# A change to a kernel

A Trainium2 kernel in raw Bass. Each change is traced through the code before it is run; then its result is given, and at the end why.

## The inputs

From the reference program:

~~~python
D_MODEL = 1024
BATCH = 1
SEQ = 256
DEPTH = 2
HEAD_DIM = 64
CHUNK = 64
FOX_HEADS = 4
FOX_BLOCK = 128
GLA_HEADS = 4
GLA_LOWRANK = 16
GLA_TAU = 16.0
RET_HEADS = 4
ROPE_THETA = 10000.0
SSD_HEADS = 8
SSD_GROUPS = 2
SSD_STATE = 64
SSD_CONV = 4
SSD_INNER = SSD_HEADS * HEAD_DIM
SSD_CONV_CH = SSD_INNER + 2 * SSD_GROUPS * SSD_STATE
FOX_W = FOX_HEADS * HEAD_DIM
GLA_W = GLA_HEADS * HEAD_DIM
RET_W = RET_HEADS * HEAD_DIM
N_BRANCH = 4
FFN_HIDDEN = ((8 * D_MODEL + 3 * 256 - 1) // (3 * 256)) * 256
NORM_EPS = 1e-6
IN_SPLITS = (FOX_W, FOX_W, FOX_W, FOX_HEADS,
             GLA_W, GLA_W, GLA_W, GLA_LOWRANK, GLA_W,
             RET_W, RET_W, RET_W, RET_W,
             SSD_INNER, SSD_CONV_CH, SSD_HEADS,
             N_BRANCH * D_MODEL)
N_IN = sum(IN_SPLITS)
GRID_W = 64
CTX_LEN = 256
N_MIXERS = 4
N_MOD = 9
D_FF = 2816
EPS = 1e-6
ROPE_BASE = 10000.0
ROPE_DIM = 64
Q_BLOCK = 128
NEG_INF = -1e30
MLA_HEADS = 8
MLA_Q_RANK = 512
MLA_KV_RANK = 256
NA_KH = 8
def setup_inputs(seed=0):
    out = dict(first_inputs(seed))
    for name, value in second_inputs(seed + 1).items():
        if name != "x":
            out[name + "_2"] = value
    return out
def setup_inputs(seed=0):
    import zlib
    import numpy as np
    out = dict(_drawn_inputs(seed))
    spreads = {}
    factors = {'ln2': 3.012,
     'fox_qn': 8.0,
     'fox_kn': 8.0,
     'gla_b': 2.96,
     'gla_norm': 5.442,
     'ret_norm': 6.031,
     'ssd_conv_b': 6.034,
     'ssd_norm': 3.913,
     'ctx_2': 3.469,
     'mod_b_2': 4.761,
     'norm_g_2': 8.0,
     'final_norm_g_2': 2.799,
     'mla_q_norm_2': 8.0,
     'mla_kv_norm_2': 8.0,
     'mla_w_uq_2': 3.53,
     'swa_sink_2': 8.0}
    for name, (base, spread) in spreads.items():
        noise = np.random.default_rng([zlib.crc32(name.encode()), seed]).standard_normal(out[name].shape)
        drawn = base * np.exp(spread * noise) if base else spread * noise
        out[name] = jnp.asarray(drawn.astype(out[name].dtype))
    for name, factor in factors.items():
        out[name] = (out[name] * factor).astype(out[name].dtype)
    return out
~~~

## The kernel

This version passes the check below. Parts that the changes do not touch are left out, as marked.

~~~python
from contextlib import ExitStack, contextmanager
import numpy as np
import concourse.bass as bass
from concourse import mybir
F32 = mybir.dt.float32
F32R = mybir.dt.float32r
I32 = mybir.dt.int32
ALU = mybir.AluOpType
ACT = mybir.ActivationFunctionType
AX_X = mybir.AxisListType.X
P = 128
D = 1024
KT = D // P
SEQ = 256
TT = SEQ // P
CTX = 256
BOTH = SEQ + CTX
DEPTH = 2
# ... lines 19 to 23 left out
FF = 2816
FT = FF // P
# ... lines 26 to 28 left out
MOD_T = N_MOD * KT
# ... lines 30 to 32 left out
MLA_SCALE = float((128 + 64) ** -0.5)
SWA_SCALE = 0.125
# ... lines 35 to 38 left out
FF_PARTS = ((0, 8), (8, 15), (15, FT))
# ... lines 40 to 45 left out
OPEN = {"proj": 3, "ffi": 3, "down": 3, "qkv": 3, "gate": 0, "wo": 1, "mlao": 1, "swao": 1}
# ... lines 47 to 115 left out
    for tag, lots_, is_split in order:
# ... lines 117 to 124 left out
LOTS, RAW, SPLIT = stage_table()
# ... lines 126 to 132 left out
    def made(self, sem, key, inc=1):
        self.count[sem] = self.count.get(sem, 0) + inc
        assert (sem, key) not in self.event, (sem, key)
# ... lines 136 to 138 left out
def build(nc, old, x_in, ctx_in, pos_in, const_in, const1_in, par_in, w_proj, w_gate, w_up, w_out, ffn_in1, ffn_out1,
          mod_w, c_in, ffn_in2, ffn_out2, w_down, w_uq, w_ukv, w_mla_o, w_qkv, w_swa_o, out):
    plan = Plan(old)
    with ExitStack() as ctx:
# ... lines 143 to 147 left out
        def mark(name, key, inc=1):
            plan.made(name, key, inc)
            return sem(name), inc
        def done(name, key):
            if old is not None and (name, key) in old.alias:
                name, key = "free", old.alias[name, key]
            if name == "free":
                name = f"bank{bank_index.get(key, 0)}_free"
            return sem(name), plan.value(name, key)
# ... lines 157 to 163 left out
        def bank_free(key):
            b = ring["n"] % RING
            ring["n"] += 1
            plan.banks[key] = b
            name = f"bank{b}_free"
            before = plan.count.get(name, 0)
            plan.made(name, key)
            return sem(name), before
        def bank_of(key):
            return psum[:, bank_index.get(key, 0), :]
        def freed(key, name=None, event=None):
            assert key not in plan.taken, key
            plan.taken.add(key)
            if name:
                plan.alias[name, event] = key
            return sem(f"bank{bank_index.get(key, 0)}_free"), 1
# ... lines 180 to 186 left out
        psum = ctx.enter_context(nc.psum_tensor("psum", [P, 8, 512], F32))[:, :, :]
# ... lines 188 to 190 left out
        X = sb("X", [P, KT, BOTH])
        h_at = place["at"]
        HHI = sb("HHI", [P, KT, BOTH], F32R)
        b1_at = place["at"]
        HLO = sb("HLO", [P, KT, BOTH], F32R)
# ... lines 196 to 206 left out
        R = sb("R", [P, BOTH])
        const = sb("const", [P, N_CONST])
        par = sb("par", [P, N_PAR])
        MODS = sb("MODS", [P, DEPTH, MOD_T, 2])
        NAS = sb("NAS", [P, DEPTH, 3 * KT, 2])
# ... lines 212 to 230 left out
        def carve(parts, start=0):
            views, at = {}, start
            for name, *shape in parts:
                size = int(np.prod(shape))
                v = arena[:, at:at + size]
                if len(shape) == 2:
                    v = v.rearrange("p (a b) -> p a b", a=shape[0])
                elif len(shape) == 3:
                    v = v.rearrange("p (a b c) -> p a b c", a=shape[0], b=shape[1])
                views[name] = v
                at += size
            assert at <= ARENA, at
            views["end"] = at
            return views
# ... lines 245 to 257 left out
        d1 = carve([("XDT", TT, 512), ("CZ", 2, SEQ), ("CB", 2, CAUSAL),
                    ("L", SSD_HEADS, CAUSAL), ("OD", 4, SEQ), ("OQ", 4, SEQ)], m1["end"])
        d2 = carve([("DX", 1, SEQ), ("DA", 1, SEQ), ("DL", 1, SEQ), ("CS", 1, SEQ), ("NCS", 1, SEQ), ("AE", 1, 1)],
                   small["end"])
# ... lines 262 to 267 stand in the diff
        T1, SQ1 = (carve([("b", KT, SEQ)], at)["b"] for at in (m1["end"], m1["end"] + 6144))
        T2, SQA = (carve([("b", KT, BOTH)], at)["b"] for at in (0, KT * BOTH))
        mg = carve([("tmp", 4, 512)], m1["end"] + 8192)["tmp"]
        def first(tag):
            return tag[0] in ("n1", "n2")
        def h_of(tag):
# ... lines 274 to 279 stand in the diff
                    ("VM", 4, 1024), ("CQ", 6, BOTH), ("PTX", 4, SEQ), ("PTC", 2, SEQ), ("NM", 1, 8), ("RS", 1, 8), ("RC", 1, 8)])
        n = MLA_H * BOTH + 4 * BOTH + 4 * SEQ
        b2.update({k: v for k, v in carve([("SQ2", 6, BOTH)], n).items() if k != "end"})
        n += MLA_H * BOTH + BOTH + 5 * SEQ
        b2.update({k: v for k, v in carve([("RM", 2, BOTH)], n).items() if k != "end"})
# ... lines 285 to 311 left out
        def lo_ready(tag, k):
            return sem("weights_lo"), SPLIT_AT[tag, k] + 1
        def lot_done(tag, k):
            return done("filled", ("lot", tag, k))
        def lot_event(ins, tag, k):
            ins.then_inc(*mark("filled", ("lot", tag, k)))
# ... lines 318 to 324 left out
        def split_blocks(tag, j, k, c):
            s = split_slot(tag, j)
            return tuple(w[:, s, 0:k * c].rearrange("p (k c) -> p k c", k=k) for w in (whi, wlo))
# ... lines 328 to 340 left out
        def _(sp):
# ... lines 342 to 348 left out
            def ffo(tag, w):
                stream(sp, tag, lambda j: w[j // 3][:, FF_PARTS[j % 3][0] * P:FF_PARTS[j % 3][1] * P],
                       lambda j: (FF_PARTS[j % 3][1] - FF_PARTS[j % 3][0]) * P)
            for l in range(DEPTH):
                stream(sp, f"proj{l}", tiles(w_proj[l]))
                if l == 0:
                    sp.dma_start(const1[:, :], const1_in).then_inc(*mark("const1_loaded", 0, 16))
                    sp.dma_start(CROW.rearrange("p s k -> p (s k)"), c_in.to_broadcast([P, 2 * D])).then_inc(*mark("c_loaded", 0, 16))
# ... lines 357 to 359 left out
                if l == DEPTH - 1:
                    sp.wait_ge(*done("merged_t", (l, KT - 1)))
                    sp.dma_start(X[:, :, SEQ:BOTH], ctx_in).then_inc(*mark("ctx_loaded", 0, 16))
# ... lines 363 to 368 left out
                    stream(sp, "down", tiles(w_down))
                    stream(sp, "uq", tiles(w_uq))
                    stream(sp, "ukv", tiles(w_ukv))
                    stream(sp, "mlao", tiles(w_mla_o))
                else:
                    stream(sp, "qkv", tiles(w_qkv))
# ... lines 375 to 377 left out
            sp.wait_ge(*done("normed", ("final", KT - 1)))
# ... lines 379 to 384 left out
        def _(pe):
            ident, ones, heads64 = cst("ident"), cst("ones"), cst("heads64")
            mm = pe.matmul
            def head_row(heads, h, n):
                return cst("ident", heads)[:, h:h + 1].to_broadcast([heads, n])
            def norm_sum(tag, n):
# ... lines 391 to 396 stand in the diff
                return mm(out_, w[1], a[0], start=False, stop=stop)
            def open_wide(tag, keys, widths, h, ready):
                for j, key in enumerate(keys):
                    pe.wait_ge(*lo_ready(tag, j))
                    pe.wait_ge(*bank_free(key))
                for c in range(KT):
                    pe.wait_ge(*ready(c))
                    for j, (key, n) in enumerate(zip(keys, widths)):
                        w = split_blocks(tag, j, KT, P)
                        last = mm3(bank_of(key)[:, 0:n], (w[0][:, c, :], w[1][:, c, :]), (h[0][:, c, 0:n], h[1][:, c, 0:n]),
# ... lines 407 to 412 stand in the diff
                return last
            def dense_lot(tag, k, n, h):
                pe.wait_ge(*lo_ready(tag, k))
                w = split_blocks(tag, k, KT, P)
                pe.wait_ge(*bank_free((tag, k)))
                lot_event(tile3(bank_of((tag, k)), w, h, n), tag, k)
            def dense(tag, n, h, ready):
                first = OPEN[tag.rstrip("0123456789")]
# ... lines 421 to 430 stand in the diff
                        pe.wait_ge(*done("hidden", (tag, b - 1)))
                    w = split_blocks(tag_out, k, b - a, P)
                    tkey = (tag, "o", k // 3)
                    if k % 3 == 0:
                        pe.wait_ge(*bank_free(tkey))
                    bank = bank_of(tkey)
                    for c in range(a, b):
# ... lines 438 to 443 stand in the diff
                    if part == 0:
                        pe.wait_ge(*bank_free(keys + (tt,)))
                    bank = bank_of(keys + (tt,))
# ... lines 447 to 451 left out
            def project(l):
                tag, h = f"proj{l}", h_of(("n1", l))
                open_wide(tag, [("p", l, name) for name in PROJ_LOTS[:OPEN["proj"]]], [SEQ] * OPEN["proj"], h, lambda c: done("h_ready", (("n1", l), c)))
                for j, name in enumerate(PROJ_LOTS):
# ... lines 456 to 458 left out
                    pe.wait_ge(*lo_ready(tag, j))
                    if "." in name:
                        last = values3(("p", l, name[:2]), tag, j, int(name[3]), TT, h)
                    else:
                        key = ("p", l, name)
                        pe.wait_ge(*bank_free(key))
                        last = tile3(bank_of(key), split_blocks(tag, j, KT, P), h, SEQ)
                    lot_event(last, tag, j)
            def head_sums(key, src, wait, n=512):
                pe.wait_ge(*done(*wait))
                pe.wait_ge(*bank_free(key))
                bank = bank_of(key)
                mm(bank[:, 0:n], heads64, flat(src), start=True, stop=True).then_inc(*mark("filled", key))
            def fox_pe(l, j):
# ... lines 473 to 476 left out
                if FOX_SCORES <= j < FOX_SCORES + HEADS:
# ... lines 478 to 481 left out
                    for qt in range(TT):
                        nk, q = P * (qt + 1), slice(qt * P, qt * P + P)
                        pe.wait_ge(*bank_free(("fs", l, h, qt)))
# ... lines 485 to 605 left out
            def ssd_pe(l):
# ... lines 607 to 625 left out
                for g in range(2):
                    pe.wait_ge(*bank_free(("cb", l, g)))
# ... lines 628 to 632 left out
                for h in range(SSD_HEADS):
                    pe.wait_ge(*bank_free(("sg", l, h)))
# ... lines 635 to 640 left out
                pe.wait_ge(*bank_free(("yss", l)))
# ... lines 642 to 646 left out
            def merge_pe(l):
# ... lines 648 to 651 left out
                for b in range(10 * KT):
# ... lines 653 to 656 left out
                    half = int(c >= 4)
                    key = ("up", l, m, half)
                    if c in (0, 4):
                        pe.wait_ge(*bank_free(key))
# ... lines 661 to 667 left out
                    elif b % 8 == 7:
                        lot_event(last, tag, j)
                dense(f"wo{l}", SEQ, h_of(("n1", l)), lambda c: done("merged", (l, c)))
            def turned(key, event, src):
                pe.wait_ge(*done(*event))
# ... lines 673 to 679 stand in the diff
                    bank = bank_of(("mss", part))
                    for k in range(a, b):
                        last = mm(bank, ones, b2["SQ2"][:, k, :], start=(k == a), stop=(k == b - 1))
# ... lines 683 to 685 left out
                for j in range(6):
                    pe.wait_ge(*loaded("uq", j))
                    w = raw_blocks("uq", j, 8, P)
                    for t in range(2):
                        key = ("uq", 2 * j + t)
                        pe.wait_ge(*bank_free(key))
# ... lines 692 to 696 left out
                for j in range(2):
                    pe.wait_ge(*loaded("ukv", j))
                    w = raw_blocks("ukv", j, 8, P)
                    for t in range(4):
                        key = ("kn", 4 * j + t)
                        pe.wait_ge(*bank_free(key))
# ... lines 703 to 708 left out
                for half in range(2):
                    pe.wait_ge(*loaded("ukv", 2 + half))
                    w = raw_blocks("ukv", 2 + half, 2, 512)
                    for kt in range(4):
                        key = ("mv", kt, half)
                        pe.wait_ge(*bank_free(key))
# ... lines 715 to 722 left out
                def scores(h):
                    p, i = slice(HD * (h % 2), HD * (h % 2) + HD), h // 2
                    KA, KR = b2["KA"][p, 0, :], b2["KR"][p, 0, :]
                    for qt in range(4):
                        pe.wait_ge(*bank_free(("ms", h, qt)))
# ... lines 728 to 740 left out
                def transposes(h):
                    for qt in range(4):
                        nk = 4 if qt < 2 else 2
                        pe.wait_ge(*done("mla_p", (h, qt)))
                        pe.wait_ge(*bank_free(("mt", h, qt)))
# ... lines 746 to 749 left out
                def attend(h):
                    pe.wait_ge(*done("mla_pt", (h, 3)))
                    pe.wait_ge(*bank_free(("mo", h)))
# ... lines 753 to 759 left out
                scores(0)
                for h in range(MLA_H):
                    transposes(h)
# ... lines 763 to 772 stand in the diff
                        last = tile3(bank_of(("sq", j)), split_blocks("qkv", j, KT, P), (HHI, HLO), SEQ)
                    else:
                        last = values3(("sv",), "qkv", j, j - 10, 4, (HHI, HLO))
                    lot_event(last, "qkv", j)
# ... lines 777 to 783 stand in the diff
                pe.wait_ge(*done("swa_kr", 1))
                def scores(t):
                    pe.wait_ge(*done("swa_qx", t))
                    for qt in range(2):
                        q = slice(qt * P, qt * P + P)
                        banks = []
                        for i in range(2):
                            pe.wait_ge(*bank_free(("ws", 2 * t + i, qt)))
# ... lines 792 to 803 left out
                def transposes(t):
                    for h in (2 * t, 2 * t + 1):
                        for qt in range(2):
                            pe.wait_ge(*done("swa_p", (h, qt)))
                            pe.wait_ge(*bank_free(("wt", h, qt)))
# ... lines 809 to 812 left out
                def attend(t):
                    pe.wait_ge(*bank_free(("wo2", t)))
# ... lines 815 to 835 left out
            for l in range(DEPTH):
                norm_sum(("n1", l), SEQ)
                project(l)
                gla_pe(l)
                ret_pe(l)
# ... lines 841 to 855 stand in the diff
            A = act.activation
            one, eps = cst("one"), cst("eps")
            def square(tag, n, t):
                A(sq_of(tag)[:, t, 0:n], X[:, t, 0:n], ACT.Square).then_inc(*mark("squares", (tag, t)))
            def split(tag, k):
                i = SPLIT_AT[tag, k]
                if i >= SLOTS:
                    act.wait_ge(*lot_done(*SPLIT[i - SLOTS]))
                act.wait_ge(*loaded(tag, k))
                A(whi[:, i % SLOTS, :], wring[:, raw_slot(tag, k), :], ACT.Copy).then_inc(sem("weights_hi"), 1)
            def split_ahead(tag, k):
                if ahead(tag, k):
# ... lines 868 to 881 stand in the diff
                out_ = flat(out_)
                A(out_, bank[:, 0:n], ACT.Ln, bias=eps, scale=1.0 / count).then_inc(*freed(bank_key))
                act.wait_ge(*done("free", bank_key))
                A(out_, out_, ACT.Exp, scale=-0.5).then_inc(*mark(name, key))
            def ffn(tag_in, tag_out, tag, n, norm, norm_n):
                hi, _, S_ = hid_of(tag)
                for j in range(FT):
                    k, slot = 2 * j + 1, j % 2
                    act.wait_ge(*lot_done(tag_in, k))
                    A(S_[:, slot, 0:n], bank_of((tag_in, k))[:, 0:n], ACT.Silu).then_inc(*freed((tag_in, k), "silu", (tag, j)))
                    split_ahead(tag_in, k - 1)
                    split_ahead(tag_in, k)
# ... lines 894 to 906 stand in the diff
                    if name in PROJ_ACT:
                        dst, key = PROJ_ACT[name], ("p", l, name)
                        act.wait_ge(*lot_done(tag, j))
# ... lines 910 to 924 left out
            def gate_step(l, before, part=None):
                for k in GATE_LOTS[before] if part is None else [GATE_LOTS[before][part]]:
                    act.wait_ge(*lot_done(f"gate{l}", k))
# ... lines 928 to 930 left out
            def softplus_parts(ax, src, name, key, wait):
# ... lines 932 to 934 left out
                A(ax, ax, ACT.Ln, bias=cst("one", ax.shape[0]), scale=1.0).then_inc(*mark(name, key))
            def fox_act(l, j):
                if j == FOX_SQUARES:
                    act.wait_ge(*done("fox_pj", (l, 3)))
                    A(t1["A0"], PJ[:, FQ:FQ + 4, :], ACT.Square).then_inc(*mark("fox_sq", l))
# ... lines 940 to 1032 left out
            def mla_act():
# ... lines 1034 to 1062 left out
                def exps(h):
                    for qt in range(4):
# ... lines 1065 to 1069 left out
                        ins = A(mla_pr(h, qt), bank[:, 0:nk], ACT.Exp, bias=b2["NM"][:, 0, i:i + 1],
                                scale=MLA_SCALE, accum_out=b2["RS"][:, 0, i:i + 1])
# ... lines 1072 to 1089 left out
            def swa_act():
# ... lines 1091 to 1100 left out
                def exps(t):
                    for h in (2 * t, 2 * t + 1):
                        for qt in range(2):
# ... lines 1104 to 1107 left out
                            A(b3["PR"][:, i, :], bank, ACT.Exp, bias=b3["NM"][:, 0, i:i + 1],
                                        scale=SWA_SCALE, accum_out=b3["RS"][:, 0, i:i + 1]).then_inc(*freed(("ws", h, qt), "swa_e", (h, qt)))
                            A(b3["ES"][:, 0, i:i + 1], prm("sink", 0)[:, h:h + 1], ACT.Exp,
                                   bias=b3["NM"][:, 0, i:i + 1]).then_inc(*mark("swa_es", (h, qt)))
                exps(0)
                exps(1)
                for t in range(8):
# ... lines 1115 to 1126 left out
                    A(HHI[:, t, 0:SEQ], bank[:, 0:SEQ], ACT.Copy).then_inc(*mark("swa_ohi", t))
            def norm_hi(tag, n, l=None, n3=None):
                hi, _, T = h_of(tag)
                for k in range(KT):
                    act.wait_ge(*done("normed", (tag, k)))
                    if l is None:
                        ins = A(hi[:, k, 0:n], T[:, k, 0:n], ACT.Copy)
                    else:
                        for s in range(n // SEQ):
                            w = slice(s * SEQ, s * SEQ + SEQ)
                            ins = A(hi[:, k, w], T[:, k, w], ACT.Identity, bias=MODS[:, l, 3 * n3 * KT + k, s:s + 1], scale=1.0)
                    ins.then_inc(*mark("h_hi", (tag, k)))
# ... lines 1139 to 1149 left out
            for l in range(DEPTH):
# ... lines 1151 to 1161 left out
                residual(f"wo{l}", ("n2", l), SEQ)
                rsqrt(R[:, 0:SEQ], ("ss", ("n2", l)), SEQ, D, "factor", ("n2", l))
                norm_hi(("n2", l), SEQ)
                if l:
                    act.wait_ge(*done("ctx_loaded", 0))
# ... lines 1167 to 1182 stand in the diff
        def _(dve):
            v = dve
            TTN, TS, STT = dve.tensor_tensor, dve.tensor_scalar, dve.scalar_tensor_tensor
            half, half8, quarter = cst("half"), cst("half8"), cst("quarter")
            ln = lambda ins: link(dve, "dve_step", ins)
            def angles():
                v.wait_ge(*done("pos_loaded", 0))
                T = [PJ[:, i, :] for i in range(4)]
# ... lines 1191 to 1204 left out
            def split(tag, k):
                v.wait_ge(*hi_ready(tag, k))
                i = split_slot(tag, k)
                TTN(wlo[:, i, :], wring[:, raw_slot(tag, k), :], whi[:, i, :].bitcast(F32), ALU.subtract).then_inc(sem("weights_lo"), 1)
                if (tag, k) in MOD_BEHIND:
                    mod_lot(*divmod(MOD_BEHIND[tag, k], MOD_T))
            def split_ahead(tag, k):
                if ahead(tag, k):
                    split(*ahead(tag, k))
            def mod_lot(l, t):
# ... lines 1215 to 1233 left out
                for i in both:
# ... lines 1235 to 1237 left out
                    elif c in (2, 8):
                        ins = TS(MODS[:, l, chunk, i], MODS[:, l, chunk, i], 0.5, None, ALU.mult)
                if c % 3 == 1 or c in (2, 8):
                    ln(ins)
            def add_square(tag, n, t):
# ... lines 1243 to 1248 stand in the diff
                    if n3 is None:
                        ins = STT(T[:, k, 0:n], X[:, k, 0:n], col(name, l, k), R[:, 0:n], ALU.mult, ALU.mult)
                    else:
                        for s in range(n // SEQ):
                            w = slice(s * SEQ, s * SEQ + SEQ)
                            ins = STT(T[:, k, w], X[:, k, w], NAS[:, l, n3 * KT + k, s:s + 1], R[:, w], ALU.mult, ALU.mult)
                    ins.then_inc(*mark("normed", (tag, k)))
                def rest(k):
                    v.wait_ge(*done("h_hi", (tag, k)))
                    if n3 is None:
                        ins = TTN(lo[:, k, 0:n], T[:, k, 0:n], hi[:, k, 0:n].bitcast(F32), ALU.subtract)
                    else:
                        for s in range(n // SEQ):
                            w = slice(s * SEQ, s * SEQ + SEQ)
                            ins = STT(lo[:, k, w], T[:, k, w], MODS[:, l, 3 * n3 * KT + k, s:s + 1], hi[:, k, w].bitcast(F32),
                                      ALU.add, ALU.subtract)
                    ins.then_inc(*mark("h_ready", (tag, k)))
                v.wait_ge(*done("factor", tag))
                for k in range(KT + 1):
                    if k < KT:
                        scaled(k)
                    if k >= 1 and tag != "final":
                        rest(k - 1)
            def project(l):
                tag = f"proj{l}"
                for j, name in enumerate(PROJ_LOTS):
                    key = ("p", l, name)
                    if name in PROJ_DVE:
                        dst = PROJ_DVE[name]
                        v.wait_ge(*lot_done(tag, j))
                        v.tensor_copy(PJ[:, dst, :], bank_of(key)[:, 0:SEQ]).then_inc(*freed(key, ("fox_pj", "gla_pj", "ret_pj")[dst // 4], (l, dst % 4)))
                    elif name == "misc":
                        v.wait_ge(*lot_done(tag, j))
                        bank = bank_of(key)
                        TS(small["FX"][0:HEADS, 0, :], bank[0:HEADS, 0:SEQ], col("fox_bf", l, 0, HEADS), None, ALU.add).then_inc(*mark("fox_fx", l))
                        v.tensor_copy(small["GLR"][0:LOWRANK, 0, :], bank[32:32 + LOWRANK, 0:SEQ]).then_inc(*mark("glr", l))
                        TS(d2["DX"][0:SSD_HEADS, 0, :], bank[64:64 + SSD_HEADS, 0:SEQ], col("dt_bias", l, 0, SSD_HEADS), None,
                           ALU.add).then_inc(*freed(key, "ssd_dx", l))
                    elif name[3:] == "1":
                        b = PROJ_V[name[:2]]
                        v.wait_ge(*lot_done(tag, j))
# ... lines 1290 to 1316 left out
                    ln(v.tensor_tensor_scan(CC, cst("ones", HEADS)[:, 0:1].to_broadcast([HEADS, SEQ]), FX, 0.0, ALU.mult, ALU.add))
# ... lines 1318 to 1340 left out
            def gla_dve(l):
# ... lines 1342 to 1386 left out
                S = g1["S"]
# ... lines 1388 to 1439 left out
                ln(v.tensor_tensor_scan(CS, cst("ones", SSD_HEADS)[:, 0:1].to_broadcast([SSD_HEADS, SEQ]), DA, 0.0, ALU.mult, ALU.add))
# ... lines 1441 to 1456 left out
            def ssd_dve(l):
# ... lines 1458 to 1473 left out
                for h in range(SSD_HEADS):
# ... lines 1475 to 1479 left out
                    TTN(d1["L"][:, h, :], d1["L"][:, h, :], d1["CB"][:, h // 4, :], ALU.mult).then_inc(*mark("ssd_w", (l, h)))
                gate_step(l, "yo")
                for t in range(4):
                    v.wait_ge(*done("filled", ("yo", l, t)))
                    bank = bank_of(("yo", l, t))
                    STT(d1["OD"][:, t, :], XC[:, t, :], col("ssd_d", l, t), bank[:, 0:SEQ], ALU.mult, ALU.add).then_inc(*freed(("yo", l, t)))
                    dve.wait_ge(*done("free", ("yo", l, t)))
                    v.wait_ge(*done("silu_gate", (l, 4 + t)))
                    TTN(d1["OD"][:, t, :], d1["OD"][:, t, :], SG[:, 4 + t, :], ALU.mult).then_inc(*mark("ssd_od", (l, t)))
# ... lines 1489 to 1493 left out
            def merge_dve(l):
                gate_step(l, "up")
                for m in range(KT):
# ... lines 1497 to 1507 left out
                    TTN(a[:, 0:SEQ], a[:, 0:SEQ], a[:, SEQ:512], ALU.add).then_inc(*mark("merged_t", (l, m)))
# ... lines 1509 to 1515 left out
                residual(f"wo{l}", ("n2", l))
            def merged_lo(l, m):
                v.wait_ge(*done("merged_hi", (l, m)))
# ... lines 1519 to 1531 stand in the diff
                    return
                for s in range(n // SEQ):
                    w = slice(s * SEQ, s * SEQ + SEQ)
                    ins = STT(X[:, m, w], bank[:, w], MODS[:, l, coef * KT + m, s:s + 1], X[:, m, w], ALU.mult, ALU.add)
                ins.then_inc(*freed(key, "x_ready", event))
            def ffn(tag_in, tag_out, tag, n, norm, norm_n, coef=None, l=0):
                hi, lo, S_ = hid_of(tag)
                for j in range(FT):
                    k, slot, up = 2 * j + 1, j % 2, (tag_in, 2 * j)
                    v.wait_ge(*done("silu", (tag, j)))
                    TTN(S_[:, slot, 0:n], S_[:, slot, 0:n], bank_of(up)[:, 0:n], ALU.mult).then_inc(*freed(up, "hid_t", (tag, j)))
                    split_ahead(tag_in, k - 1)
                    split_ahead(tag_in, k)
# ... lines 1545 to 1560 stand in the diff
                for j in range(4):
                    TS(kz[:, 2 * j:2 * j + 2, :], kr, quarter[:, j:j + 1], None, ALU.mult).then_inc(*mark(name, j))
            def turn(dst, src, key, a, b):
                v.wait_ge(*done("filled", key))
                TTN(a, src, cst("cos2"), ALU.mult)
                TTN(b, bank_of(key)[:, 0:SEQ], cst("sin2"), ALU.mult).then_inc(*freed(key))
                v.wait_ge(*done("free", key))
                return TTN(dst, a, b, ALU.add)
            def mla_dve():
# ... lines 1570 to 1573 left out
                for t in range(6):
                    v.wait_ge(*done("mla_r", t // 4))
                    g = col("q_norm", 0, t) if t < 4 else col("kv_norm", 0, t - 4)
                    STT(b2["CQ"][:, t, :], b2["CQ"][:, t, :], g, b2["RM"][:, t // 4, :], ALU.mult, ALU.mult).then_inc(*mark("mla_c", t))
# ... lines 1578 to 1657 left out
            for l in range(DEPTH):
# ... lines 1659 to 1662 left out
                gla_dve(l)
                ret_dve(l)
                ssd_dve(l)
# ... lines 1666 to 1679 stand in the diff
def constants():
    t, t1 = np.zeros((P, N_CONST), np.float32), np.zeros((P, N_CONST1), np.float32)
    def put(name, v):
# ... lines 1683 to 1711 left out
def kernel(**inputs):
# ... lines 1713 to 1723 left out
    def halved(w):
        return asc(w.reshape(P, 2, SLOT).transpose(1, 0, 2))
# ... lines 1726 to 1792 left out
    ffo = lambda w: asc(w.reshape(FT, P, KT, P).transpose(2, 1, 0, 3)).reshape(KT, P, FT * P)
# ... lines 1794 to 1826 left out
~~~

## The check

Each version is built for the chip and then run in the instruction-level simulator with its race detector on. The run must end, and the outputs must be finite and agree with the reference within bounds. A version can fail by a data race, a semaphore race, a deadlock, NaN or inf, wrong values, a read of memory that it has not written, or a refusal by the build. The simulator fills memory that was never written with NaN and refuses most reads of bytes that still belong to an earlier tile.

## Change 1, to the kernel above

~~~diff
--- before.py
+++ after.py
@@ -262,6 +262,7 @@
         HIDHI = sb("HIDHI", [P, FT, BOTH], F32R, at=arena_at)
         HIDLO = sb("HIDLO", [P, FT, BOTH], F32R, at=arena_at + FT * BOTH)
         S = carve([("S", 2, BOTH)], 2 * FT * BOTH)["S"]
+        NORMED = carve([("S", 4, SEQ)], 2 * FT * BOTH)["S"]
         HIDHI1 = sb("HIDHI1", [P, FT, SEQ], F32R, at=arena_at)
         HIDLO1 = sb("HIDLO1", [P, FT, SEQ], F32R, at=arena_at + FT * SEQ)
         S1 = carve([("S", 2, SEQ)], 2 * FT * SEQ)["S"]
@@ -274,6 +275,12 @@
             return (HHI1, HLO1, T1) if first(tag) else (HHI, HLO, T2)
         def sq_of(tag):
             return SQ1 if first(tag) else SQA if tag[0] == "b2" else SQ
+        def halved(tag):
+            return tag[0] in ("b0", "b1") or tag == ("b2", 0)
+        def seqs(s_):
+            return slice(s_ * SEQ, s_ * SEQ + SEQ)
+        def halves_of(tag):
+            return (1, 0) if tag == ("b0", 0) else (0, 1)
         def hid_of(tag):
             return (HIDHI1, HIDLO1, S1) if first(tag) else (HIDHI, HIDLO, S)
         b2 = carve([("QN", MLA_H, BOTH), ("QR", 4, BOTH), ("QX", 4, SEQ), ("KN", MLA_H, BOTH), ("KA", 1, BOTH), ("KR", 1, SEQ), ("TMP", 4, SEQ),
@@ -391,6 +398,10 @@
                 pe.wait_ge(*bank_free(("ss", tag)))
                 pe.wait_ge(*done("sq_sum", (tag, KT - 1)))
                 mm(bank_of(("ss", tag))[:, 0:n], ones, R[:, 0:n], start=True, stop=True).then_inc(*mark("filled", ("ss", tag)))
+            def half_sum(tag, s_):
+                pe.wait_ge(*bank_free(("ss", tag, s_)))
+                pe.wait_ge(*done("sq_sum", (tag, s_, KT - 1)))
+                mm(bank_of(("ss", tag, s_))[:, 0:SEQ], ones, R[:, seqs(s_)], start=True, stop=True).then_inc(*mark("filled", ("ss", tag, s_)))
             def mm3(out_, w, a, start, stop):
                 mm(out_, w[0], a[0], start=start, stop=False)
                 mm(out_, w[0], a[1], start=False, stop=False)
@@ -407,6 +418,22 @@
                                    c == 0, c == KT - 1)
                         if c == KT - 1:
                             lot_event(last, tag, j)
+            def open_halves(tag, keys, norm):
+                one_, two = halves_of(norm)
+                for j, key in enumerate(keys):
+                    pe.wait_ge(*lo_ready(tag, j))
+                    pe.wait_ge(*bank_free(key))
+                for s_ in (one_, two):
+                    for c in range(KT):
+                        pe.wait_ge(*done("h_ready", (norm, s_, c)))
+                        for j, key in enumerate(keys):
+                            w = split_blocks(tag, j, KT, P)
+                            last = mm3(bank_of(key)[:, seqs(s_)], (w[0][:, c, :], w[1][:, c, :]),
+                                       (HHI[:, c, seqs(s_)], HLO[:, c, seqs(s_)]), c == 0, c == KT - 1)
+                            if s_ == two and c == KT - 1:
+                                lot_event(last, tag, j)
+                        if s_ == one_ and c == 2:
+                            half_sum(norm, two)
             def tile3(bank, w, h, n):
                 for c in range(KT):
                     last = mm3(bank[:, 0:n], (w[0][:, c, :], w[1][:, c, :]), (h[0][:, c, 0:n], h[1][:, c, 0:n]), c == 0, c == KT - 1)
@@ -421,10 +448,19 @@
                 open_wide(tag, [(tag, k) for k in range(first)], [n] * first, h, ready)
                 for k in range(first, LOTS[tag]):
                     dense_lot(tag, k, n, h)
-            def ffn(tag_in, tag_out, tag, n):
-                dense(tag_in, n, h_of(tag), lambda c: done("h_ready", (tag, c)))
+            def dense_behind(tag, norm):
+                first = 3 if norm == ("b0", 0) else 2
+                open_halves(tag, [(tag, k) for k in range(first)], norm)
+                for k in range(first, LOTS[tag]):
+                    dense_lot(tag, k, BOTH, (HHI, HLO))
+            def ffn(tag_in, tag_out, tag, n, norm):
+                if halved(tag):
+                    dense_behind(tag_in, tag)
+                else:
+                    dense(tag_in, n, h_of(tag), lambda c: done("h_ready", (tag, c)))
                 hi, lo, _ = hid_of(tag)
-                for k in range(LOTS[tag_out]):
+                tail = 3 if n == BOTH and halved(norm) else 0
+                for k in range(LOTS[tag_out] - tail):
                     pe.wait_ge(*lo_ready(tag_out, k))
                     a, b = FF_PARTS[k % 3]
                     if k < 3:
@@ -438,6 +474,28 @@
                         last = mm3(bank[:, 0:n], (w[0][:, c - a, :], w[1][:, c - a, :]), (hi[:, c, 0:n], lo[:, c, 0:n]),
                                    c == 0, c == FT - 1)
                     lot_event(last, tag_out, k)
+                    if norm == ("b0", 0) and k == 12:
+                        half_sum(norm, 1)
+                if not tail:
+                    return
+                tkey = (tag, "o", KT - 1)
+                for s_ in range(2):
+                    for k in range(LOTS[tag_out] - tail, LOTS[tag_out]):
+                        if s_ == 0:
+                            pe.wait_ge(*lo_ready(tag_out, k))
+                            if k % 3 == 0:
+                                pe.wait_ge(*bank_free(tkey))
+                        a, b = FF_PARTS[k % 3]
+                        w = split_blocks(tag_out, k, b - a, P)
+                        for c in range(a, b):
+                            last = mm3(bank_of(tkey)[:, seqs(s_)], (w[0][:, c - a, :], w[1][:, c - a, :]),
+                                       (hi[:, c, seqs(s_)], lo[:, c, seqs(s_)]), c == 0, c == FT - 1)
+                        if s_:
+                            lot_event(last, tag_out, k)
+                            if k % 3 == 0:
+                                half_sum(norm, 0)
+                        elif k % 3 == 2:
+                            last.then_inc(*mark("filled", ("half", tag_out, KT - 1)))
             def values3(keys, tag, j, part, tiles_, h):
                 w = split_blocks(tag, j, KT // 2, 256)
                 for tt in range(tiles_):
@@ -673,7 +731,7 @@
                 pe.wait_ge(*bank_free(key))
                 mm(bank_of(key)[:, 0:SEQ], cst("turn"), src, start=True, stop=True).then_inc(*mark("filled", key))
             def mla_pe():
-                dense("down", BOTH, (HHI, HLO), lambda c: done("h_ready", (("b1", 0), c)))
+                dense_behind("down", ("b1", 0))
                 pe.wait_ge(*done("mla_sq", 5))
                 for part, (a, b) in enumerate(((0, 4), (4, 6))):
                     pe.wait_ge(*bank_free(("mss", part)))
@@ -763,10 +821,27 @@
                     if h + 1 < MLA_H:
                         scores(h + 1)
                     attend(h)
-                dense("mlao", BOTH, (HHI, HLO), lambda c: done("mla_o", c))
+                open_wide("mlao", [("mlao", 0)], [BOTH], (HHI, HLO), lambda c: done("mla_o", c))
+                for k in range(1, 5):
+                    dense_lot("mlao", k, BOTH, (HHI, HLO))
+                for s_ in range(2):
+                    for k in range(5, KT):
+                        if s_ == 0:
+                            pe.wait_ge(*lo_ready("mlao", k))
+                            pe.wait_ge(*bank_free(("mlao", k)))
+                        w = split_blocks("mlao", k, KT, P)
+                        for c in range(KT):
+                            last = mm3(bank_of(("mlao", k))[:, seqs(s_)], (w[0][:, c, :], w[1][:, c, :]),
+                                       (HHI[:, c, seqs(s_)], HLO[:, c, seqs(s_)]), c == 0, c == KT - 1)
+                        if s_ == 0:
+                            last.then_inc(*mark("filled", ("half", "mlao", k)))
+                        else:
+                            lot_event(last, "mlao", k)
+                            if k == 5:
+                                half_sum(("b2", 0), 0)
             def swa_pe():
-                open_wide("qkv", [("sq", j) for j in range(OPEN["qkv"])], [BOTH, BOTH, SEQ], (HHI, HLO), lambda c: done("h_ready", (("b1", 1), c)))
-                for j in range(OPEN["qkv"], 12):
+                open_halves("qkv", [("sq", j) for j in range(2)], ("b1", 1))
+                for j in range(2, 12):
                     pe.wait_ge(*lo_ready("qkv", j))
                     if j < 10:
                         pe.wait_ge(*bank_free(("sq", j)))
@@ -777,7 +852,7 @@
                     if j == 3:
                         for i in range(2):
                             turned(("tk", i), ("swa_kab", i), b3["KAB"][:, i, 0:SEQ])
-                    elif j < 10:
+                    elif 4 <= j < 10:
                         turned(("tq", j - 4), ("swa_qs", j - 4), b3["QS"][:, j - 4, :])
                 for t in (6, 7):
                     turned(("tq", t), ("swa_qs", t), b3["QS"][:, t, :])
@@ -841,15 +916,14 @@
                 ssd_pe(l)
                 merge_pe(l)
                 norm_sum(("n2", l), SEQ)
-                ffn(f"ffi{l}", f"ffo{l}", ("n2", l), SEQ)
+                ffn(f"ffi{l}", f"ffo{l}", ("n2", l), SEQ, ("b0", 0) if l else ("n1", 1))
             for l in range(DEPTH):
-                norm_sum(("b0", l), BOTH)
-                ffn(f"ffi2{l}0", f"ffo2{l}0", ("b0", l), BOTH)
-                norm_sum(("b1", l), BOTH)
+                ffn(f"ffi2{l}0", f"ffo2{l}0", ("b0", l), BOTH, ("b1", l))
                 (mla_pe, swa_pe)[l]()
                 n = BOTH if l == 0 else SEQ
-                norm_sum(("b2", l), n)
-                ffn(f"ffi2{l}1", f"ffo2{l}1", ("b2", l), n)
+                if l:
+                    norm_sum(("b2", l), n)
+                ffn(f"ffi2{l}1", f"ffo2{l}1", ("b2", l), n, "final" if l else ("b0", 1))
             norm_sum("final", SEQ)
         @block.scalar
         def _(act):
@@ -868,14 +942,46 @@
                     split(*ahead(tag, k))
             def logarithm_table():
                 A(SPARE[:, 0:1], one, ACT.Ln)
+            def square_half(tag, s_, t):
+                A(sq_of(tag)[:, t, seqs(s_)], X[:, t, seqs(s_)], ACT.Square).then_inc(*mark("squares", (tag, s_, t)))
+            def half_factor(tag, s_):
+                rsqrt(R[:, seqs(s_)], ("ss", tag, s_), SEQ, D, "factor", (tag, s_))
+            def half_hi(tag, s_, tiles_, l, n3):
+                for k in tiles_:
+                    act.wait_ge(*done("normed", (tag, s_, k)))
+                    A(HHI[:, k, seqs(s_)], NORMED[:, k % 4, :], ACT.Identity, bias=MODS[:, l, 3 * n3 * KT + k, s_:s_ + 1],
+                      scale=1.0).then_inc(*mark("h_hi", (tag, s_, k)))
+            def half_tail(tag, lots_, tiles_, norm):
+                n3, l = int(norm[0][1]), norm[1]
+                for t in tiles_:
+                    act.wait_ge(*done("half_ready", (tag, t)))
+                    square_half(norm, 0, t)
+                split_ahead(tag, lots_[0])
+                half_factor(norm, 0)
+                half_hi(norm, 0, range(2), l, n3)
+                for t in tiles_[:-1]:
+                    act.wait_ge(*done("x_ready", (tag, t)))
+                    square_half(norm, 1, t)
+                half_hi(norm, 0, range(2, 3), l, n3)
+                act.wait_ge(*done("x_ready", (tag, tiles_[-1])))
+                square_half(norm, 1, tiles_[-1])
+                half_hi(norm, 0, range(3, KT), l, n3)
+                half_factor(norm, 1)
+                half_hi(norm, 1, range(KT), l, n3)
+                for k in lots_[1:]:
+                    split_ahead(tag, k)
             def residual(tag, norm, n):
                 logarithm_table()
-                for k in range(KT):
+                tail = 3 if halved(norm) else 0
+                for k in range(KT - tail):
                     if k < KT - 1:
                         split_ahead(tag, k)
                     act.wait_ge(*done("x_ready", (tag, k)))
                     square(norm, n, k)
-                split_ahead(tag, KT - 1)
+                if tail:
+                    half_tail(tag, range(5, 8), range(5, 8), norm)
+                else:
+                    split_ahead(tag, KT - 1)
             def rsqrt(out_, bank_key, n, count, name, key):
                 act.wait_ge(*done("filled", bank_key))
                 bank = bank_of(bank_key)
@@ -894,13 +1000,31 @@
                     act.wait_ge(*done("hid_t", (tag, j)))
                     A(hi[:, j, 0:n], S_[:, slot, 0:n], ACT.Copy).then_inc(*mark("hid_hi", (tag, j)))
                 logarithm_table()
-                for k in range(3 * KT):
+                tail = 3 if n == BOTH and halved(norm) else 0
+                for k in range(3 * KT - tail):
                     if k < 3 * KT - 1:
                         split_ahead(tag_out, k)
                     if k % 3 == 2:
-                        act.wait_ge(*done("x_ready", (tag_out, k // 3)))
-                        square(norm, norm_n, k // 3)
+                        m = k // 3
+                        act.wait_ge(*done("x_ready", (tag_out, m)))
+                        if norm == ("b0", 0):
+                            square_half(norm, 0, m)
+                            if m < 4:
+                                square_half(norm, 1, 2 * m)
+                                square_half(norm, 1, 2 * m + 1)
+                            else:
+                                if m == 4:
+                                    half_factor(norm, 1)
+                                half_hi(norm, 1, range(2 * m - 8, 2 * m - 6), 0, 0)
+                        else:
+                            square(norm, norm_n, m)
+                if tail:
+                    half_tail(tag_out, range(21, 24), range(7, 8), norm)
+                    return
                 split_ahead(tag_out, 3 * KT - 1)
+                if norm == ("b0", 0):
+                    half_factor(norm, 0)
+                    half_hi(norm, 0, range(KT), 0, 0)
             def project(l):
                 tag = f"proj{l}"
                 for j, name in enumerate(PROJ_LOTS):
@@ -1167,16 +1291,13 @@
                     act.wait_ge(*done("h_ready", (("n2", l), KT - 1)))
                 ffn(f"ffi{l}", f"ffo{l}", ("n2", l), SEQ, *((("b0", 0), BOTH) if l else (("n1", 1), SEQ)))
             for l in range(DEPTH):
-                rsqrt(R[:, 0:BOTH], ("ss", ("b0", l)), BOTH, D, "factor", ("b0", l))
-                norm_hi(("b0", l), BOTH, l, 0)
                 ffn(f"ffi2{l}0", f"ffo2{l}0", ("b0", l), BOTH, ("b1", l), BOTH)
-                rsqrt(R[:, 0:BOTH], ("ss", ("b1", l)), BOTH, D, "factor", ("b1", l))
-                norm_hi(("b1", l), BOTH, l, 1)
                 (mla_act, swa_act)[l]()
                 n = BOTH if l == 0 else SEQ
                 residual(("mlao", "swao")[l], ("b2", l), n)
-                rsqrt(R[:, 0:n], ("ss", ("b2", l)), n, D, "factor", ("b2", l))
-                norm_hi(("b2", l), n, l, 2)
+                if l:
+                    rsqrt(R[:, 0:n], ("ss", ("b2", l)), n, D, "factor", ("b2", l))
+                    norm_hi(("b2", l), n, l, 2)
                 ffn(f"ffi2{l}1", f"ffo2{l}1", ("b2", l), n, *((("b0", 1), BOTH) if l == 0 else ("final", SEQ)))
             rsqrt(R[:, 0:SEQ], ("ss", "final"), SEQ, D, "factor", "final")
         @block.vector
@@ -1243,6 +1364,62 @@
                 v.wait_ge(*done("squares", (tag, t)))
                 TTN(R[:, 0:n], R[:, 0:n], sq_of(tag)[:, t, 0:n], ALU.add).then_inc(*mark("sq_sum", (tag, t)))
                 v.wait_ge(*done("sq_sum", (tag, t)))
+            def add_square_half(tag, s_, t):
+                v.wait_ge(*done("squares", (tag, s_, t)))
+                r = R[:, seqs(s_)]
+                TTN(r, r, sq_of(tag)[:, t, seqs(s_)], ALU.add).then_inc(*mark("sq_sum", (tag, s_, t)))
+                v.wait_ge(*done("sq_sum", (tag, s_, t)))
+            def half_scaled(tag, s_, k, l, n3):
+                STT(NORMED[:, k % 4, :], X[:, k, seqs(s_)], NAS[:, l, n3 * KT + k, s_:s_ + 1], R[:, seqs(s_)], ALU.mult,
+                    ALU.mult).then_inc(*mark("normed", (tag, s_, k)))
+            def half_rest(tag, s_, k, l, n3):
+                v.wait_ge(*done("h_hi", (tag, s_, k)))
+                STT(HLO[:, k, seqs(s_)], NORMED[:, k % 4, :], MODS[:, l, 3 * n3 * KT + k, s_:s_ + 1],
+                    HHI[:, k, seqs(s_)].bitcast(F32), ALU.add, ALU.subtract).then_inc(*mark("h_ready", (tag, s_, k)))
+            def half_norm(tag, s_, l, n3):
+                v.wait_ge(*done("factor", (tag, s_)))
+                for k in range(KT + 1):
+                    if k < KT:
+                        half_scaled(tag, s_, k, l, n3)
+                    if k:
+                        half_rest(tag, s_, k - 1, l, n3)
+            def add_half(m, bank, s_, coef, l):
+                return STT(X[:, m, seqs(s_)], bank[:, seqs(s_)], MODS[:, l, coef * KT + m, s_:s_ + 1], X[:, m, seqs(s_)],
+                           ALU.mult, ALU.add)
+            def half_tail(tag, lots_, keys, norm, coef, l_in):
+                n3, l = int(norm[0][1]), norm[1]
+                tiles_ = range(KT - len(keys), KT)
+                def second(m, key):
+                    v.wait_ge(*lot_done(tag, lots_[m - tiles_[-1] - 1]))
+                    add_half(m, bank_of(key), 1, coef, l_in).then_inc(*freed(key, "x_ready", (tag, m)))
+                for m, key in zip(tiles_, keys):
+                    v.wait_ge(*done("filled", ("half", tag, m)))
+                    add_half(m, bank_of(key), 0, coef, l_in).then_inc(*mark("half_ready", (tag, m)))
+                    add_square_half(norm, 0, m)
+                split_ahead(tag, lots_[0])
+                v.wait_ge(*done("factor", (norm, 0)))
+                s, r = (lambda k: half_scaled(norm, 0, k, l, n3)), (lambda k: half_rest(norm, 0, k, l, n3))
+                s(0)
+                s(1)
+                r(0)
+                s(2)
+                r(1)
+                for m, key in zip(tiles_[:-1], keys):
+                    second(m, key)
+                s(3)
+                r(2)
+                second(tiles_[-1], keys[-1])
+                s(4)
+                r(3)
+                for m in tiles_:
+                    add_square_half(norm, 1, m)
+                for k in range(5, KT):
+                    s(k)
+                    r(k - 1)
+                r(KT - 1)
+                half_norm(norm, 1, l, n3)
+                for k in lots_[1:]:
+                    split_ahead(tag, k)
             def norm(tag, n, name, l, n3=None):
                 hi, lo, T = h_of(tag)
                 def scaled(k):
@@ -1519,13 +1696,17 @@
                 TTN(HLO1[:, m, :], mg[:, 2 * (m % 2), 0:SEQ], HHI1[:, m, :].bitcast(F32), ALU.subtract).then_inc(*mark("merged", (l, m)))
             def residual(tag, norm, coef=None, n=SEQ, l=0):
                 ln(v.memset(R[:, 0:n], 0.0))
-                for k in range(KT):
+                tail = 3 if halved(norm) else 0
+                for k in range(KT - tail):
                     v.wait_ge(*lot_done(tag, k))
                     add_tile(k, bank_of((tag, k)), (tag, k), coef, n, (tag, k), l)
                     if k < KT - 1:
                         split_ahead(tag, k)
                     add_square(norm, n, k)
-                split_ahead(tag, KT - 1)
+                if tail:
+                    half_tail(tag, range(5, 8), [(tag, k) for k in range(5, 8)], norm, coef, l)
+                else:
+                    split_ahead(tag, KT - 1)
             def add_tile(m, bank, key, coef, n, event, l=0):
                 if coef is None:
                     TTN(X[:, m, 0:n], X[:, m, 0:n], bank[:, 0:n], ALU.add).then_inc(*freed(key, "x_ready", event))
@@ -1545,16 +1726,36 @@
                     v.wait_ge(*done("hid_hi", (tag, j)))
                     TTN(lo[:, j, 0:n], S_[:, slot, 0:n], hi[:, j, 0:n].bitcast(F32), ALU.subtract).then_inc(*mark("hidden", (tag, j)))
                 ln(v.memset(R[:, 0:norm_n], 0.0))
-                for k in range(3 * KT):
+                if norm == ("b0", 0):
+                    v.wait_ge(*done("ctx_loaded", 0))
+                tail = 3 if n == BOTH and halved(norm) else 0
+                for k in range(3 * KT - tail):
                     m, bkey = k // 3, (tag, "o", k // 3)
                     if k % 3 == 2:
                         v.wait_ge(*lot_done(tag_out, k))
                         add_tile(m, bank_of(bkey), bkey, coef, n, (tag_out, m), l)
                     if k < 3 * KT - 1:
                         split_ahead(tag_out, k)
-                    if k % 3 == 2:
+                    if k % 3 == 2 and norm == ("b0", 0):
+                        add_square_half(norm, 0, m)
+                        if m < 4:
+                            add_square_half(norm, 1, 2 * m)
+                            add_square_half(norm, 1, 2 * m + 1)
+                        else:
+                            if m == 4:
+                                v.wait_ge(*done("factor", (norm, 1)))
+                            for i in (2 * m - 8, 2 * m - 7):
+                                half_scaled(norm, 1, i, 0, 0)
+                            for i in (2 * m - 8, 2 * m - 7):
+                                half_rest(norm, 1, i, 0, 0)
+                    elif k % 3 == 2:
                         add_square(norm, norm_n, m)
+                if tail:
+                    half_tail(tag_out, range(21, 24), [(tag, "o", KT - 1)], norm, coef, l)
+                    return
                 split_ahead(tag_out, 3 * KT - 1)
+                if norm == ("b0", 0):
+                    half_norm(norm, 0, 0, 0)
             def rope_keys(src, kr, kz, tmp, name):
                 ln(rope(kr[:, :, 0:SEQ], src[:, :, 0:SEQ], cst("cos2"), cst("sin2"), tmp[:, 0:2, 0:SEQ], tmp[:, 2:4, 0:SEQ]))
                 ln(v.tensor_copy(kr[:, :, SEQ:BOTH], src[:, :, SEQ:BOTH]))
@@ -1666,14 +1867,12 @@
                 merge_dve(l)
                 norm(("n2", l), SEQ, "ln2", l)
                 ffn(f"ffi{l}", f"ffo{l}", ("n2", l), SEQ, *((("b0", 0), BOTH) if l else (("n1", 1), SEQ)))
-            v.wait_ge(*done("ctx_loaded", 0))
             for l in range(DEPTH):
-                norm(("b0", l), BOTH, None, l, 0)
                 ffn(f"ffi2{l}0", f"ffo2{l}0", ("b0", l), BOTH, ("b1", l), BOTH, 2, l)
-                norm(("b1", l), BOTH, None, l, 1)
                 (mla_dve, swa_dve)[l]()
                 n = BOTH if l == 0 else SEQ
-                norm(("b2", l), n, None, l, 2)
+                if l:
+                    norm(("b2", l), n, None, l, 2)
                 ffn(f"ffi2{l}1", f"ffo2{l}1", ("b2", l), n, *((("b0", 1), BOTH) if l == 0 else ("final", SEQ)), 8, l)
             norm("final", SEQ, "final_g", 0)
     return plan
~~~

### Trace

1. Hunks in order.
- `NORMED` [P,4,256] is carved at `2*FT*BOTH`, the same start as `S`.
- Helpers: `halved`, `seqs`, `halves_of`.
- PE: `half_sum` (bank `("ss",tag,s_)`), `open_halves`, `dense_behind`. `ffn` gets a split tail with the event `("half",tag_out,7)`.
- PE: `down` and `qkv` open by halves, and `mlao` lots 5-7 run by halves. The `swa_pe` loop starts at j=2 with `4 <= j < 10`. `norm_sum` goes for b0, b1 and (b2,0).
- ACT: `square_half`, `half_factor`, `half_hi`, `half_tail`, with new `residual` and `ffn` branches. The full-width `rsqrt` and `norm_hi` calls go.
- DVE: half helpers, `half_tail`, new `residual` and `ffn` branches. The `ctx_loaded` wait moves into `ffn`, and three `norm` calls go.

2. Aliases. `S` covers arena words 22528-23551, and `NORMED` (4×256) covers the same words. DVE's last read of `S` is the `hidden` TTN. Its first `NORMED` write lies behind `lot_done(tag_out,..)`, and PE reaches that only after `done("hidden",(tag,b-1))`. In the other direction, the next Silu into `S` needs `lot_done(tag_in,1)`, which needs the last `h_ready`, marked by the last reader of `NORMED`. In `b2`, VM spans 14080-18175 and CQ 18176-21247 with KA/KR/TMP counted, taking MLA_H=8. PTX, PTC and the small views then end at 22808, so PTC overlaps `NORMED`. Those are attention buffers, consumed before `mla_o`, and the (b2,0) `NORMED` writes follow `mlao` matmuls that wait for `mla_o`. The `sb` placement of SQ is left out.

3. PSUM flags. Does half 1's `start=True` spoil half 0? The Trainium skill, "PSUM — Partial Sum Buffer", states that `first_mm` clears the written-bits of the whole bank but not the data. In `open_halves` and both tails, the first half's group ends at `c == KT-1` (or `FT-1`) before the other half starts, so nothing accumulates on cleared bits. `half_sum` uses its own bank.

4. Bank conflict in the FFN tail. PE accumulates `bank_of(tkey)[:, 0:256]` over k=21,22,23, marks `("half",tag_out,7)`, and goes straight to s_=1. For s_=1 the waits are skipped, because `if s_ == 0:` guards `lo_ready` and `bank_free`. It writes `bank_of(tkey)[:, 256:512]` with 24 matmuls for k=21 (c=0..7), stalls in `half_sum(norm,0)`, and then runs k=22 and 23.
DVE does `v.wait_ge(*done("filled", ("half", tag, m)))` and then `add_half(m, bank_of(key), 0, ...)`, which reads `bank[:, 0:256]` of the same bank on 128 partitions. That instruction marks `half_ready`, and only ACT waits for it. PE's first wait that depends on it is `sq_sum (norm,0,7)` in `half_sum`, after the k=21 matmuls. Nothing orders DVE's read of columns 0-255 against PE's writes of columns 256-511. The same PSUM page states that two engines on one bank and quadrant collide even at disjoint columns, and that the guard must be by bank. DVE is released by the `("half",tag_out,7)` event while PE goes straight on, so they can overlap. This is a bank conflict. It first occurs in `ffo200` (tag (b0,0), norm (b1,0), n=BOTH).

5. The same shape in `mlao`. PE marks half 5, 6, 7 and then writes bank 5 columns 256-511 with no wait. DVE's read of bank 5 half 0 is ordered only behind `("half","mlao",5)`. For banks 6 and 7, `half_sum((b2,0),0)` after k=5 waits for `sq_sum (…,0,7)`, which follows all three reads. Only bank 5 is open, and it comes later than step 4.

6. The (b0,0) branch in `ffo1`, which runs earlier. ACT's context squares follow `act.wait_ge(*done("ctx_loaded", 0))`. `square_half(norm,1,·)` covers tiles 0-7 over m=0..3. `half_sum(norm,1)` at k=12 waits for `sq_sum (1,7)`, which DVE produces at k=11 after `lot_done(11)`, and PE has already issued that. At k=14 ACT runs `half_factor(1)` and DVE waits for `factor`. m=4..7 use slots 0,1 / 2,3 / 0,1 / 2,3. A slot's reuse follows DVE's own `half_rest` read, which waited for `h_hi`. An `add_square_half` with its self-wait on `sq_sum` lies between them. This branch closes.

7. Does (b0,0) half 0 get a sum? `open_halves` with `halves_of` = (1,0) calls `half_sum(norm, two)` with two=0 at c==2. The banks held are 3 open plus ss, and (ss,1) was freed at m=4. DVE's `half_norm(norm,0)` waits for `factor (norm,0)`, which ACT marks after that fill. All half 1 `h_ready` events exist by k=23. No cycle forms here. The value of RING is left out.

8. Tail liveness, FFN. ACT's `half_hi(0, range(2))` needs s(0) and s(1), and DVE issues both before r(0). ACT's `half_hi` 2 needs s(2), issued after r(0). ACT then waits for `x_ready 7`, which DVE gives after r(2) and `lot_done(lots_[-1])` = 23. PE reaches lot 23 once `half_sum(0)` passes. ACT squares half 1 and runs h_hi 3..7. DVE runs s(4), r(3), `add_square_half(1,7)`, s5 and on. PE's `half_sum(1)` at c=2 of half 0 gets `sq_sum (1,7)` without any need of PE. Splits: lots 22 and 23 are held while `split_ahead(21)` splits one further lot. `open_halves` needs two lots of the next tag before the deferred splits run. Whether `ahead` has already covered those two depends on `ahead` and SLOTS, which are left out. The reduction to `first = 2` fits that budget, but it cannot be confirmed.

9. Slots in `half_tail`. s(4) overwrites slot 0, read by r(0), with r(1), s(3), r(2) and `second` between them. s(5) follows r(3) and the self-waiting sum. In `half_norm`, scaled(4) follows rest(0) by several instructions. These are same-engine write-after-read pairs. s(k) waits are implied through `h_hi`: r(3) waits for `h_hi 3`, while rest(0) itself has no completion wait in `half_norm`. The removed `T` buffer had no reuse within a norm. This is a further possible race report, met first in `half_norm((b0,0),0)`.

10. `swa_pe`. j=2 now goes through `tile3(..., SEQ)`, the width `open_wide` gave it. `4 <= j < 10` keeps j=2 from asking for `("tq",-2)`. HHI and HLO are fully ready, since `open_halves` waited for all 16 `h_ready` events. R: `add_square` on tiles 0-6 runs full width after the memset, each half adds its last tile, and each `rsqrt` overwrites its half only after that half's fill. The values stay right.

11. Weighing. The arithmetic, flags and waits trace cleanly as far as printed. The firm fault is step 4: DVE reads half of a PSUM bank while PE writes the other half, with no ordering, on every schedule. Step 5 repeats it, and step 9 is a weaker candidate. A deadlock through the weight slots (step 8) is possible but rests on unseen lines. The forecast is a data race, a PSUM bank conflict in the tail of `ffo200`.

Verdict before the run: it fails with a data race (chance of passing: 30 in 100).

### Result

The version failed with a data race.

~~~text
PsumBankConflict: PSUM bank conflict (core 0): DVE READ(psum) and the earlier PE WRITE(psum) both use PSUM bank 5, partitions 0-31, and nothing orders them: the earlier instruction is PE instruction #8861 and engine DVE is only synchronized with PE instructions through #8842.
Prior Instruction I-11471 :  PE Matmult out=[dt.float32@psum_set+2816:[[4096, 128], [1, 256]]] in=[dt.float32r@HIDHI_72_set+3328:[[11264, 128], [1, 256]], dt.float32r@whi_50_set+3840:[[4096, 128], [1, 128]]] start_tensor_calc=False stop_tensor_calc=False tile_size=(128, 128) tile_position=(0, 0) 
Current Instruction I-25465 : DVE TensorScalarPtr wait:S[filled]>=504 out=[dt.float32@X_52_set+3584:[[4096, 128], [1, 256]]] in=[dt.float32@psum_set+2560:[[4096, 128], [1, 256]], dt.float32@MODS_67_set+46:[[288, 128], [1, 1]], dt.float32@X_52_set+3584:[[4096, 128], [1, 256]]] op0=AluOpType.mult reverse0=False op1=AluOpType.add reverse1=False apply_transpose=False is_tensor_scalar_addr=False is_scalar_tensor_tensor=True is_tensor_tensor_scan=False negate_second_output=False  update:S[half_ready]++1
~~~

## Trying a fix

Step 4 found this. PE #8861 writes `psum` +2816, bank 5 columns 256-511, at c=6 of k=21; DVE reads +2560. `X` +3584 and `MODS` +46 give tile 7, coefficient 2, layer 0: `ffo200`. PE must await `half_ready` before half 1, also in step 5's `mlao`.

~~~diff
--- before.py
+++ after.py
@@ -481,4 +481,6 @@
                 tkey = (tag, "o", KT - 1)
                 for s_ in range(2):
+                    if s_:
+                        pe.wait_ge(*done("half_ready", (tag_out, KT - 1)))
                     for k in range(LOTS[tag_out] - tail, LOTS[tag_out]):
                         if s_ == 0:
@@ -826,4 +828,6 @@
                     dense_lot("mlao", k, BOTH, (HHI, HLO))
                 for s_ in range(2):
+                    if s_:
+                        pe.wait_ge(*done("half_ready", ("mlao", 5)))
                     for k in range(5, KT):
                         if s_ == 0:
~~~

`half_ready` is marked by the DVE read itself and needs only half 0's fill, so PE cannot wait in a cycle there. In `mlao` the wait covers bank 5, and `half_sum` already covers banks 6 and 7. No bank or space is added. What remains is a fault hidden behind the first, above all the weight slots of step 8, since `ahead` is not printed. The slot reuse of step 9 looks ordered through `h_hi` and `normed`. Passing is likelier than not. Chance of passing: 77 in 100.

The patched version passed the check.

The run confirms that `half_ready` orders the two uses of the bank; the patched version was not run on a chip. It cures the fault and keeps the split. PE gives up starting half 1 while DVE reads half 0. The `mlao` wait was not tested alone, so its need is not proven by a run. The forecast's banks 5, 6 and 7 should read the banks of `("mlao", 5)`, `("mlao", 6)` and `("mlao", 7)`: `bank_free` deals banks from a ring.

## Why change 1 failed

The Trainium skill, "PSUM — Partial Sum Buffer", gives the rule: two engines on one bank and quadrant collide even at disjoint columns, with error status 1004 and wrong reads. A chip would meet this fault whenever the two accesses overlap in time (not run). Before the change, DVE read only after `lot_done`, when PE had finished with the bank, and PE took a bank again only behind `bank_free`.

The trace in hindsight. Step 4 decided it, with the right pair, the right rule and the right place. Step 2 is wrong in its `b2` offsets, which are 1024 words too high. With MLA_H=8, VM spans 13056-17151, CQ spans 17152-20223, and PTX, PTC and the small views end at 21784. That is below the start of `NORMED` at 22528, so PTC does not overlap it. The error did not affect the verdict. Step 1 goes too far where it says that the full-width calls and three `norm` calls go: for `b2` they stay under `if l:`. Step 10's count of full-width squares, tiles 0-6, holds for the FFN tails only; in `mlao` they are tiles 0-4, and each half adds its last three.

The fault of step 5 was not reached in the failing run. Its banks 5, 6 and 7 are lot numbers; the ring decides the physical banks. Step 8 rested on the left-out `ahead` and SLOTS, step 7 on RING, and step 2 on an assumed MLA_H=8 and on the unseen placement of SQ. The patched version leaves the split order, the `NORMED` alias and the slot reuse of step 9 as they are, and the checker reports no deadlock or race there. That pass settles nothing about the chip.

To carry over. When a matmul output is split into column halves so that one half is read early, check which bank each half lands in. If PE still writes the bank while DVE or ACT reads or writes other columns of it in the same 32-partition quadrant, look for the wait that orders the two.
